# A change to a kernel

A Trainium2 kernel in raw Bass. Each change is traced through the code before it is run; then its result is given, and at the end why.

## The inputs

From the reference program:

~~~python
D_MODEL = 1024
BATCH = 1
SEQ = 256
DEPTH = 2
N_BRANCH = 4
HEAD_DIM = 64
BRANCH_WIDTH = D_MODEL // N_BRANCH
N_HEADS = BRANCH_WIDTH // HEAD_DIM
NORM_EPS = 1e-6
RW_DECAY_LORA = 64
RW_AAA_LORA = 64
RW_GATE_LORA = 128
RW_DECAY_SCALE = 0.606531
RW_LN_EPS = 64e-5
SB_BLOCK = 128
RET_CHUNK = 128
RET_GN_EPS = 1e-5
ROPE_BASE = 10000.0
CONV_WIDTH = 31
CONV_LN_EPS = 1e-5
D_FF = 2816
N_EXPERTS = 8
TOP_K = 2
D_FF_EXPERT = 1408
MOE_BLOCK = 256
RW_IN = 3 * BRANCH_WIDTH + RW_DECAY_LORA + RW_AAA_LORA + RW_GATE_LORA
SB_IN = 3 * BRANCH_WIDTH
RET_IN = 4 * BRANCH_WIDTH
CONV_IN = 2 * BRANCH_WIDTH
N_IN = RW_IN + SB_IN + RET_IN + CONV_IN
MIX_SPLITS = [RW_IN, RW_IN + SB_IN, RW_IN + SB_IN + RET_IN]
RW_SPLITS = [BRANCH_WIDTH, 2 * BRANCH_WIDTH, 3 * BRANCH_WIDTH,
             3 * BRANCH_WIDTH + RW_DECAY_LORA, 3 * BRANCH_WIDTH + RW_DECAY_LORA + RW_AAA_LORA]
RMS_EPS = 1e-6
ROPE_THETA = 500000.0
SSD_HEAD_DIM = 64
SSD_D_INNER = D_MODEL
SSD_GROUPS = 4
def setup_inputs(seed=0):
    out = dict(first_inputs(seed))
    for name, value in second_inputs(seed + 1).items():
        if name != "x":
            out[name + "_2"] = value
    return out
def setup_inputs(seed=0):
    import zlib
    import numpy as np
    out = dict(_drawn_inputs(seed))
    spreads = {}
    factors = {'rw_k_k': 3.319,
     'rw_ln_b': 8.0,
     'sb_q_norm': 2.706,
     'conv_b': 6.321,
     'conv_ln_b': 8.0,
     'even_conv_b_2': 6.727,
     'even_q_norm_2': 8.0,
     'even_k_norm_2': 8.0,
     'odd_norm_w_2': 6.285,
     'odd_q_norm_2': 8.0,
     'odd_k_norm_2': 8.0}
    for name, (base, spread) in spreads.items():
        noise = np.random.default_rng([zlib.crc32(name.encode()), seed]).standard_normal(out[name].shape)
        drawn = base * np.exp(spread * noise) if base else spread * noise
        out[name] = jnp.asarray(drawn.astype(out[name].dtype))
    for name, factor in factors.items():
        out[name] = (out[name] * factor).astype(out[name].dtype)
    return out
~~~

## The kernel

This version passes the check below. Parts that the changes do not touch are left out, as marked.

~~~python
import concourse.bass as bass
from concourse import mybir
from contextlib import ExitStack
from collections import namedtuple
import numpy as np
F = mybir.dt.float32
U32 = mybir.dt.uint32
I32 = mybir.dt.int32
R = mybir.dt.float32r
ALU = mybir.AluOpType
ACT = mybir.ActivationFunctionType
AX = mybir.AxisListType
# ... lines 13 to 128 left out
Load = namedtuple("Load", "src kt n turn place")
def piece_by_piece(w):
    fixed, experts = [], []
    for piece in loads(w)[0]:
        if piece.turn is None:
            fixed.append(piece.src[None])
        elif piece.turn == 0:
            experts.append(piece.src)
    def laid(pieces, n):
        out = np.zeros((n, len(pieces), 128, SLOT), np.float32)
        for j, z in enumerate(pieces):
# ... lines 140 to 146 left out
NARROW = 2
# ... lines 148 to 150 left out
def loads(w):
    out, at = [], {}
    def piece(name, j, src):
        at[name, j] = len(out)
        out.append(Load(src, src.shape[0] // 128, src.shape[1], None, sum(z.turn is None for z in out)))
    def expert_piece(name, j, W, r0, r1, c0, c1, turn):
        at[name, j] = len(out)
        out.append(Load(W[:, r0:r1, c0:c1], (r1 - r0) // 128, c1 - c0, turn, sum(z.turn == turn for z in out)))
    def cols(name, W, c0, c1):
        for j, c in enumerate(range(c0, c1, 256)):
            piece(name, j, W[:, c:min(c + 256, c1)])
    def mix(l):
        W = w["w_in"][l]
        cols(f"rw{l}", W, 0, 1024)
        cols(f"cf{l}", W, 2816, 3328)
        cols(f"sb{l}", W, 1024, 1792)
        cols(f"g3{l}", w["w_gate"][l, 3], 0, 1024)
# ... lines 168 to 248 left out
def build(nc, w, shapes, cst, par, xT, outT):
    ctx = ExitStack()
    with ctx:
        def sb(name, n, p=128, dt=F):
# ... lines 253 to 257 left out
        CT = {"c0": sb("c0", offsets(CONSTS["c0"])[1])}
        CT["c1"] = CT["c2"] = sb("c1", offsets(CONSTS["c1"])[1])
        P_ = sb("par", pn)
        X_ = sb("X", 2048)
        ring_at = nc.sbuf_base
        ring_ = sb("ring", RAW * SLOT)
        ring_lo = nc.alloc_sbuf_tensor_at("s_ring_lo", [128, RAW * SLOT], R, offset=ring_at)
        Hh_, Hl_, wh_ = (sb(k, n, dt=R) for k, n in (("Hh", 2048), ("Hl", 2048), ("wh", PARTS * SLOT)))
        R_ = sb("roots", 336)
        base = nc.sbuf_base
        A_ = sb("arena", ARENA)
        Z_ = nc.alloc_sbuf_tensor_at("s_arena_r", [128, ARENA], R, offset=base)
        B = [ctx.enter_context(nc.psum_tensor(f"b{i}", [128, 512], F)) for i in range(8)]
        LOADS, li = loads({k: np.broadcast_to(np.float32(0), n) for k, n in shapes.items()})
# ... lines 272 to 277 left out
        sems = {"PE": sem("tensor_done"), "V": sem("vector_done"), "A": sem("scalar_done"), "G": sem("gpsimd_done")}
# ... lines 279 to 330 left out
            at = ar.at
            return ar(*shape), Arena(at)(*shape, dt=R)
        def cut(P2, f):
            return tuple(f(z) for z in P2)
        def stt(e, out, a, s, b, o0, o1):
            return e.scalar_tensor_tensor(out=out, in0=a, scalar=s, in1=b, op0=o0, op1=o1)
        def ts(e, out, a, s1, s2, o0, o1=None):
            return e.tensor_scalar(out, a, s1, None, o0) if o1 is None else e.tensor_scalar(out, a, s1, s2, o0, o1)
        def tanh2(e, out, x, bias=0.0):
            return e.activation(out, x, ACT.Tanh, bias=bias, scale=0.5)
        def copy(e, out, x, scale=1.0):
            return e.activation(out, x, ACT.Copy, scale=scale)
        def exp(e, out, x, **k):
            return e.activation(out, x, ACT.Exp, **k)
        def root(e, x, y, a):
            ts(e, y.bitcast(I32), x.bitcast(I32), -0.5, 1595932665.0, MUL, ADD).then_inc(*up("V"))
            e.wait_ge(*now("V"))
            stt(e, a, y, -0.703952253, y, MUL, MUL).then_inc(*up("V"))
            e.wait_ge(*now("V"))
            e.tensor_tensor(a, a, x, MUL).then_inc(*up("V"))
            e.wait_ge(*now("V"))
            stt(e, y, a, 0.703952253 * 2.38924456, y, ADD, MUL).then_inc(*up("V"))
            e.wait_ge(*now("V"))
            stt(e, a, y, 0.375 ** 0.5, y, MUL, MUL).then_inc(*up("V"))
            e.wait_ge(*now("V"))
            e.tensor_tensor(a, a, x, MUL).then_inc(*up("V"))
            e.wait_ge(*now("V"))
            stt(e, a, a, -1.25 / 0.375 ** 0.5, a, ADD, MUL).then_inc(*up("V"))
            e.wait_ge(*now("V"))
            return stt(e, y, a, 1.875, y, ADD, MUL)
        def sums(e, cols_, tiles):
            for i in range(2):
                for j, s_ in enumerate(tiles):
                    last = mm(e, cols_[:, i, j, :], s_[:, 128 * i:128 * i + 128], c("blk")[:, 0:65:64], True)
            return last
        def spread(e, b, rs, js):
            for q, j in enumerate(js):
                for i in range(2):
                    for h in range(2):
                        last = mm(e, b[64 * h:64 * h + 64, T * q + 128 * i:T * q + 128 * i + 128],
                                  rs[:, i, j, h:h + 1].broadcast_to([128, 64]), ident, True)
            return last
        def factor_view(rs, n):
            return rs[1][:, 0:4 * n].rearrange("p (i j h) -> p i j h", i=2, h=2)
        def raw_of(i):
            s = i % RAW
            return ring_[:, s * SLOT:s * SLOT + LOADS[i].kt * LOADS[i].n]
        def parts_of(i):
            q, s = i % PARTS, i % RAW
            n = LOADS[i].kt * LOADS[i].n
            return wh_[:, q * SLOT:q * SLOT + n], ring_lo[:, s * SLOT:s * SLOT + n]
        def wts(i):
            return cut(parts_of(i), lambda z: z.rearrange("p (k n) -> p k n", k=LOADS[i].kt))
        def unsplit(e, i):
            e.wait_ge(landed[i % RAW], 16 * (i // RAW + 1))
            return raw_of(i).rearrange("p (k n) -> p k n", k=LOADS[i].kt)
        FIRST = li["xu", (0, 0, 1, 0)]
        HALVED = (0, 1, FIRST, li["exbc", 1])
        def in_halves(i, q, views):
            if i not in HALVED:
                return "%s", views
            n = LOADS[i].kt * LOADS[i].n // 2
            return "%s" if q else "%s half", [z[:, n * q:n * q + n] for z in views]
        def round_piece(e, i):
            if i == FIRST:
                e.wait_ge(expert_half, 16)
            else:
                e.wait_ge(landed[i % RAW], 16 * (i // RAW + 1))
            if i >= PARTS:
                e.wait_ge(*on("used", i - PARTS))
            for q in range(2 if i in HALVED else 1):
                if i == FIRST and q:
                    e.wait_ge(landed[i % RAW], 16 * (i // RAW + 1))
                round_part(e, i, q)
        def round_part(e, i, q):
            z, to = in_halves(i, q, (parts_of(i)[0], raw_of(i)))
            copy(e, to[0], to[1]).then_inc(*up("A", z % "hi", i))
        def pool_free(e):
            if now("G")[1]:
                e.wait_ge(*now("G"))
# ... lines 411 to 417 stand in the diff
            for q in range(2 if i in HALVED else 1):
                rest_part(e, i, q, engine)
        def rest_part(e, i, q, engine):
            hi, lo = parts_of(i)
            z, (l_, r_, h_) = in_halves(i, q, (lo, raw_of(i), hi))
            e.wait_ge(*on(z % "hi", i))
            e.tensor_tensor(l_, r_, h_.bitcast(F), SUB).then_inc(*up(engine, z % "lo", i))
        late_pieces = {li["xu", (0, 0, 1, h)] for h in range(2)}
        def rounds(e, i):
            for j in range(0 if i == 0 else i + AHEAD, min(i + AHEAD + 1, len(LOADS))):
                if j not in late_pieces and j not in unsplit_pieces:
                    round_piece(e, j)
        def rests(e, i):
            for j in range(0 if i == 0 else i + AHEAD, min(i + AHEAD + 1, len(LOADS))):
                if j not in pool_pieces and j not in late_pieces and j not in unsplit_pieces:
                    rest_piece(e, j, "V")
        def column_tile(e, i, b, rhs, q):
            wv, kt, n = wts(i), LOADS[i].kt, LOADS[i].n
            for k in range(kt):
                last = mm3(e, b[0:min(128, n - 128 * q), T * q:T * q + T], cut(wv, lambda z: z[:, k, 128 * q:128 * q + 128]),
                           cut(rhs, lambda z: z[:, k, :]), k == 0)
            return last
        def feature(e, i, b, rhs):
            e.wait_ge(*on("lo", i))
            for q in range(LOADS[i].n // 128):
                last = column_tile(e, i, b, rhs, q)
            last.then_inc(*up("PE", "used", i))
        def token(e, i, blk, b):
            wv, n = wts(i), LOADS[i].n
            if blk == 0:
                e.wait_ge(*on("lo", i))
            for k in range(8):
                last = mm3(e, b[:, 0:n], cut(H, lambda z: z[:, k, 128 * blk:128 * blk + 128]), cut(wv, lambda z: z[:, k, :]), k == 0)
            last.then_inc(*(up("PE", "used", i) if blk else up("PE", "half", i)))
        NORM_BANK = [B[4], B[4], B[4], B[4], B[3], B[0]]
        NORM_KEY = ["nm0", "nf0", "nm1", "nf1", "en", "on"]
        def x_done(n, j):
            return ("spread", 7, j) if n == 4 else ("added", n, j)
        def square(e, n, j):
            SQj = SQ[:, 2 * j:2 * j + 2, :]
            e.activation(SQj, X[:, 2 * j:2 * j + 2, :], ACT.Square).then_inc(*up("A", "square", n, j))
        def join_squares(e, n, j):
            e.wait_ge(*on("square", n, 0))
            e.wait_ge(*on("square", n, j))
            if j > 1:
                e.wait_ge(*on("joined", n, j - 1))
            e.tensor_tensor(SQ[:, 0:2, :], SQ[:, 0:2, :], SQ[:, 2 * j:2 * j + 2, :], ADD).then_inc(*up("V", "joined", n, j))
        def sum_squares(e, n, j):
            b = NORM_BANK[n]
            e.wait_ge(*on("square", n, j))
            if j == 0:
                e.wait_ge(*on("joined", n, 1 if n == 4 else 2))
            for i in range(2):
                for k in (2 * j, 2 * j + 1):
                    last = mm(e, b[:, 128 * i:128 * i + 128], SQ[:, k, 128 * i:128 * i + 128], c("ones"), k == 0 and i == 0)
            last.then_inc(*up("PE", "squares", n, j))
        def fill(e, b, n):
            for _ in range(n):
                mm(e, b[:, 0:128], c("ones"), ident, True)
        SUMMED = {4: (0, 2, 3)}
        def zeros_pe(e, b, n):
            e.wait_ge(warm, 1)
            for _ in range(n):
                mm(e, b[:, 0:128], WIDE[:, 0:128], WIDE[:, 0:128], True)
        def norm_pe(e, n):
            b, r = NORM_BANK[n], rt2[1][:, 0:2]
            e.wait_ge(*on("norm root", n))
            for i in range(2):
                last = mm(e, b[:, 128 * i:128 * i + 128], r[:, i:i + 1].broadcast_to([128, 128]), ident, True)
            last.then_inc(*up("PE", "norm wide", n))
        def begin_pe(e, n, pieces, between=None):
            for z, (i, b) in enumerate(pieces):
                wv = wts(i)
                e.wait_ge(*on("lo half" if i in HALVED else "lo", i))
                for k in range(8):
                    if i in HALVED and k == 4:
                        e.wait_ge(*on("lo", i))
                    if between and z == 0 and k == 2:
                        between()
                    if (z, k) == {0: (1, 2), 4: (1, 2), 2: (1, 0)}.get(n, (0, 7)):
# ... lines 498 to 552 left out
        def by_pairs(e, i, b, rhs, ready):
            wv = wts(i)
            e.wait_ge(*on("lo", i))
            for k in range(8):
                if k % 2 == 0:
                    e.wait_ge(*ready[k // 2])
                for q in range(LOADS[i].n // 128):
                    last = mm3(e, b[:, T * q:T * q + T], cut(wv, lambda z: z[:, k, 128 * q:128 * q + 128]), cut(rhs, lambda z: z[:, k, :]), k == q == 0)
            last.then_inc(*up("PE", "used", i))
        ar = Arena(0)
        pz = ar(8, T + 1)
        M = ar(8, T)
        merged = [ar(2, T) for _ in range(2)]
        own = ar.at
        MP = two_parts(Arena(own), 8, T)
        sq_qk, sq_v = ar(4, T), ar(2, T)
        sub1 = Arena(ar.at, ar.at + 1792)
        two_at = sub1.hi
        rqk, rv, rg = (Arena(two_at + o)(n, T) for o, n in ((0, 4), (4 * T, 2), (6 * T, 2)))
        cab = rqk
        sub2 = Arena(two_at + 4 * T, two_at + 8 * T)
        sub3 = Arena(two_at + 8 * T, two_at + 12 * T)
        rw = Arena(sub3.hi)
        rp = Arena(rw.lo)(8, T)
        Gm, Ym, AR = rw(2, 4, 256), rw(2, 4, 64), rw(2, 4, 2, 64)
        bz_at = rw.at
        rd = Arena(bz_at)(8, T)
        rw = Arena(bz_at + 8 * T)
        nb = rw(4)
        sig, aa, cum, kk, rtmp, bon, gg = (rw(2, T) for _ in range(7))
        Pp, Pi, Pm = rw(2, T), rw(2, T), rw(2, T)
        om, St = rw(2), rw(2, 128)
        la = Arena(rw.lo + 8 * T + 512)
        lw, lam, lg = la(256), la(256), la(256)
        pzf = pz.rearrange("p a b -> p (a b)")
        tok = [pzf[:, 512 * j:512 * j + 512].rearrange("p (a b) -> p a b", a=2) for j in range(3)]
        BV = [cum, sq_qk[:, 0:2, :], rqk[:, 0:2, :], cab[:, 0:2, :]]
        BP = [two_parts(Arena(at), 2, T) for at in (bz_at, sub1.lo, sub3.lo, sub2.lo)]
        s_tmp = Arena(sub1.lo)(4, T)
        s_w = [Arena(sub1.lo + 4 * T + 384 * m)(384) for m in range(2)]
        s_u = [s_tmp.rearrange("p a b -> p (a b)")[:, 512 * m:512 * m + 384] for m in range(2)]
        r_tm, r_t2 = (Arena(sub3.lo + 2 * T * m)(2, T) for m in range(2))
        r_u = [z.rearrange("p a b -> p (a b)")[:, 0:384] for z in (r_tm, r_t2)]
        c_up = Arena(sub2.lo)(2, 286)
        m3 = lambda z: z.rearrange("p a b c -> p (a b) c")
        h8 = lambda z: z.rearrange("p a b -> p (a b)").rearrange("p (a b) -> p a b", a=8)
        Xm, Tm, Am, Ym8 = h8(Arena(bz_at)(2, T)), h8(Pi), h8(Pm), m3(Ym)
        eight = lambda b: b[:, :].rearrange("p (a n) -> p a n", a=8)
        ch = lambda z: z.rearrange("p t (c n) -> p t c n", c=4)
        rtc = [z[:, 80:82] for z in rt_]
        def bank_of(u):
            return B[u] if u < 4 else B[u - 47] if u >= 47 else B[u % 2]
        def need_bank(e, l, u):
            if 4 <= u < 6:
                e.wait_ge(*on("ev", l, u - 4))
            elif 6 <= u < 47:
                e.wait_ge(*on("ev", l, u - 2))
            elif u in (47, 48):
                e.wait_ge(*on("ev", l, 46 if u == 47 else 45))
            elif u >= 49:
                e.wait_ge(*on("branch", l, 1))
        MERGES = [(i, u) for i in (1, 2, 0) for u in range(4)]
        def bulk_pe(e, l):
            def one(name, j, u):
                p = li[f"{name}{l}", j]
                need_bank(e, l, u)
                e.wait_ge(*on("lo", p))
                column_tile(e, p, bank_of(u), H, 0)
                yield
                column_tile(e, p, bank_of(u), H, 1).then_inc(*up("PE", "used", p))
            def tokens(name, j, u):
                p = li[f"{name}{l}", j]
                for i in range(2):
                    need_bank(e, l, u + i)
                    token(e, p, i, bank_of(u + i))
                    if i == 0:
                        yield
            def branch(i, j, f, b):
                p, j0 = (li[f"b{i}{l}", 0], 256 * f) if i == 3 else (li[f"b{i}{l}", f], 0)
                wv = wts(p)
                if j == 0:
                    e.wait_ge(*on("branch lo", l, i))
                e.wait_ge(*on("lo", p))
                for q in range(2):
                    for k in range(2):
                        last = mm3(e, b[:, T * q:T * q + T], cut(wv, lambda z: z[:, k, j0 + 128 * q:j0 + 128 * q + 128]),
                                   cut(BP[i], lambda z: z[:, k, :]), k == 0)
                return last
# ... lines 641 to 649 stand in the diff
                        last = mm(e, b[:, T * q:T * q + T], wv[:, k, 128 * q:128 * q + 128], M[:, k, :], k == 0)
# ... lines 651 to 656 stand in the diff
            for i in range(2):
                need_bank(e, l, 8 + i)
                for k in range(8):
                    last = mm(e, bank_of(8 + i)[:, 0:256], M[:, k, 128 * i:128 * i + 128], wv[:, k, :], k == 0)
# ... lines 661 to 667 stand in the diff
                if f == 0:
                    fill(e, bank_of(14), 11)
                last = branch(3, f, f, bank_of(14 + f))
                last.then_inc(*(up("PE", "used", li[f"b3{l}", 0]) if f == 3 else up("PE", "b3", l, f)))
                if f % 2:
                    yield
            for j in range(2):
                yield from one("rt", j, 18 + j)
                yield
            yield from tokens("rt", 2, 20)
            yield
            yield from one("rt", 3, 22)
            yield
            for n, (i, f) in enumerate(MERGES):
                yield from one(f"g{i}", f, 23 + 2 * n)
                need_bank(e, l, 24 + 2 * n)
                branch(i, f, f, bank_of(24 + 2 * n)).then_inc(*up("PE", "used", li[f"b{i}{l}", f]))
                yield
        def bulk_act(e, l):
            def out(name, j, u, dst):
                p = li[f"{name}{l}", j]
                rounds(e, p)
                yield
                e.wait_ge(*on("used", p))
                copy(e, dst, two(bank_of(u))).then_inc(*up("A", "ev", l, u))
            def tokens(name, j, u, dst):
                p = li[f"{name}{l}", j]
                rounds(e, p)
                for i in range(2):
                    if i:
                        yield
                    e.wait_ge(*on(("half", "used")[i], p))
                    copy(e, dst[:, i, :], bank_of(u + i)[:, 0:T]).then_inc(*up("A", "ev", l, u + i))
            def round_branch(i):
                e.wait_ge(*on("branch", l, i))
                copy(e, BP[i][0], BV[i]).then_inc(*up("A", "branch hi", l, i))
            for j in range(2):
                yield from out("cf", j, 4 + j, cab[:, 2 * j:2 * j + 2, :])
                yield
            for j in range(2):
                yield from out("sb", j, 6 + j, sq_qk[:, 2 * j:2 * j + 2, :])
                yield
            yield from tokens("sb", 2, 8, sq_v)
            yield
            for j in range(4):
                p = li[f"g3{l}", j]
                rounds(e, p)
                yield
                e.wait_ge(*on("used", p))
                tanh2(e, M[:, 2 * j:2 * j + 2, :], two(bank_of(10 + j))).then_inc(*up("A", "ev", l, 10 + j))
                yield
            round_branch(3)
            rounds(e, li[f"b3{l}", 0])
            yield
            yield
            e.wait_ge(*on("used", li[f"b3{l}", 0]))
            for j in range(2):
                yield from out("rt", j, 18 + j, rqk[:, 2 * j:2 * j + 2, :])
                yield
            yield from tokens("rt", 2, 20, rv)
            yield
            yield from out("rt", 3, 22, rg)
            yield
            for n, (i, f) in enumerate(MERGES):
                v, Mo = merged[n % 2], M[:, 2 * f:2 * f + 2, :]
                if f == 0:
                    round_branch(i)
                p = li[f"g{i}{l}", f]
                rounds(e, p)
                yield
                if n < 11:
                    rounds(e, p + 1)
                e.wait_ge(*on("used", p))
                if n >= 2:
                    e.wait_ge(*on("merged", l, n - 2))
                tanh2(e, v, two(bank_of(23 + 2 * n))).then_inc(*up("A", "ev", l, 23 + 2 * n))
                if i == 0:
                    e.wait_ge(*on("merged", l, n))
                    copy(e, MP[0][:, 2 * f:2 * f + 2, :], Mo, scale=0.5).then_inc(*up("A", "MP hi", l, f))
                if n == 11:
                    rounds(e, p + 1)
                yield
        def bulk_dve(e, l):
# ... lines 751 to 753 left out
            for name, n in (("cf", 2), ("sb", 3), ("g3", 4)):
# ... lines 755 to 760 left out
            for f in range(4):
                Mo = M[:, 2 * f:2 * f + 2, :]
                e.wait_ge(*(on("used", li[f"b3{l}", 0]) if f == 3 else on("b3", l, f)))
                stt(e, Mo, Mo, 1.0, two(bank_of(14 + f)), ADD, MUL).then_inc(*up("V", "ev", l, 14 + f))
# ... lines 765 to 770 left out
            for n, (i, f) in enumerate(MERGES):
# ... lines 772 to 781 left out
                stt(e, v, v, 1.0, two(bank_of(24 + 2 * n)), ADD, MUL).then_inc(*up("V", "ev", l, 24 + 2 * n))
# ... lines 783 to 875 left out
        def conf_pe(e, l):
# ... lines 877 to 905 left out
            for pair in range(2):
                e.wait_ge(*(on("ret out", l, 0) if pair else on("rotated", l, 2)))
                for k0, q0, at in ((0, 0, 0), (128, 128, 256)):
                    for m, rr in enumerate(HALVES):
# ... lines 910 to 916 left out
                for blk, at, n in ((0, 0, 256), (1, 128, 128)):
                    for m, rr in enumerate(HALVES):
# ... lines 919 to 922 left out
            yield from head_norm_pe(e, ("ret", l), rqk[:, 0:2, :], r_tm, rt_, b2, b)
# ... lines 924 to 949 left out
        def conf_dve(e, l):
# ... lines 951 to 998 left out
            for pair in range(2):
# ... lines 1000 to 1002 left out
                for m, bz_ in enumerate((b2, b)):
# ... lines 1004 to 1009 left out
            yield from head_norm_dve(e, ("ret", l), y, r_tm, rt_, b2, b, 1e-5)
# ... lines 1011 to 1041 left out
        def rwkv_pe(e, l):
# ... lines 1043 to 1073 left out
            for n, (s_, b) in enumerate(((v, b6), (sig, b7), (aa, b6))):
# ... lines 1075 to 1085 left out
            for q in range(4):
# ... lines 1087 to 1091 left out
                for h2 in range(2):
                    for s_, z in ((0, sig), (1, aa)):
                        for hh, rows in enumerate(HALVES):
# ... lines 1095 to 1119 left out
            for q in range(4):
# ... lines 1121 to 1128 left out
                if q:
# ... lines 1130 to 1132 left out
                    last.then_inc(*up("PE", "from state", l, q))
# ... lines 1134 to 1155 left out
            yield from head_norm_pe(e, ("rwkv", l), cum, rtmp, rt3, b6, b7)
# ... lines 1157 to 1216 left out
        def rwkv_dve(e, l):
# ... lines 1218 to 1308 left out
            for q in range(4):
                hs = HALVES[q % 2]
                W = rtmp[hs, 0, :]
                if q:
                    e.wait_ge(*on("from state", l, q))
# ... lines 1314 to 1328 left out
            yield from head_norm_dve(e, ("rwkv", l), cum, rtmp, rt3, b6, b7, 64e-5)
# ... lines 1330 to 1347 left out
        def mix_pe(e, l):
# ... lines 1349 to 1355 left out
            for j in range(4):
                need_bank(e, l, 47 + j)
# ... lines 1358 to 1530 left out
        def up_act(e, seq, ring, s, tmp, hid, before_hid):
# ... lines 1532 to 1534 left out
            m = LOADS[p].n // 128
# ... lines 1536 to 1549 left out
        def up_dve(e, seq, ring, s, tmp, hid, before_hid):
# ... lines 1551 to 1553 left out
            m = LOADS[p].n // 128
# ... lines 1555 to 1630 left out
        HALF = PACKED | {(NARROW, 0)}
# ... lines 1632 to 1635 left out
        unit = {x: t for t, x in enumerate(UNITS)}
        GROUP_OF = {p: g for g, ps in enumerate(GROUPS) for p in ps}
        half_units = [t for t, (p, ch, s) in enumerate(UNITS) if (p, s) in HALF]
# ... lines 1639 to 1652 left out
        def turn_jobs(p):
# ... lines 1654 to 1658 left out
            if p > DENSE:
                for s in range(SETS[p - 1]):
                    out[s if p < 8 else 4].append(("turn", p - 1, 2, s))
                for f, i in enumerate((7, 8, 9, 9) if p == 8 else (8, 9, 11, 12)):
                    out[i].append(("scatter", p - 1, f))
            if DENSE <= p < 8:
                for s in range(SETS[p]):
                    out[9 + s if p > DENSE else 11].append(("turn", p, 0, s))
                    out[15 if p == NARROW else 14 + s].append(("turn", p, 1, s))
# ... lines 1668 to 1673 left out
        def job_bank(job):
            if job[0] == "tokens":
                return B[6 + job[1]]
            return B[6] if job[0] in ("turn", "wide") or job[0] == "scatter" and job[1] == 7 and job[2] % 2 else B[7]
        def job_end(job):
            if job[0] == "turn" and job[1] == NARROW or job[0] == "gather" and job[1] == GROUP_OF[NARROW]:
                return {"turn": "hid hi", "gather": "slot hi"}[job[0]], *job[1:]
            return {"turn": "hid lo", "scatter": "spread", "gather": "slot lo", "place": "PT", "tokens": "token lo", "wide": "gates wide"}[job[0]], *job[1:]
# ... lines 1682 to 1800 left out
        def places_dve(e, g):
# ... lines 1802 to 1805 left out
            for blk in range(2):
                for n, p in enumerate(GROUPS[g]):
# ... lines 1808 to 1840 left out
        def gather_act(e, g, jj, b):
            n_ = PLACES[g]
            e.wait_ge(*on("gathered", g, jj))
            to = n_H if g == GROUP_OF[NARROW] else m_H[g % 2][0]
# ... lines 1845 to 1866 left out
        def turn_hidden_act(e, p, ch, s, b):
# ... lines 1868 to 1870 left out
            to = n_hid if p == NARROW else m_hid[s][0]
# ... lines 1872 to 1895 left out
        def expert_up_pe(e, p, ch, k, h):
            i = li["xu", (p, ch, k, h)]
            width, g = CHUNKS[ch][1], GROUP_OF[p]
            if p == NARROW:
# ... lines 1900 to 1903 left out
            if ch == 0 and k == 1:
                e.wait_ge(*on("slot hi" if p == NARROW else "slot lo", g, 2 * h + 1))
            for s in range(SETS[p]):
# ... lines 1907 to 1912 left out
                for kk in range(4):
                    if p == NARROW:
# ... lines 1915 to 1926 left out
        def expert_down_pe(e, p, half, j):
            i = li["xd", (p, half, j)]
            if p == NARROW:
# ... lines 1930 to 1933 left out
            for s in range(SETS[p]):
                b = down_bank(p, half, s)
                if half == 0:
                    e.wait_ge(*on("hid hi" if p == NARROW else "hid lo", p, j, s))
# ... lines 1938 to 1940 left out
                for k in range(4 * j, min(4 * j + 4, 11)):
                    if p == NARROW:
# ... lines 1943 to 2049 left out
        def moe_pe(e):
# ... lines 2051 to 2053 left out
            for p in range(9):
                jobs = turn_jobs(p)
                for i in range(STEPS):
# ... lines 2057 to 2061 left out
                    for job in jobs[i] if (p, i) != (8, 9) else ():
                        e.wait_ge(*on(*JOB_BEFORE[job]))
                        do = {"turn": turn_hidden_pe, "scatter": scatter_pe, "gather": gather_pe, "place": place_pe, "tokens": tokens_pe,
# ... lines 2065 to 2070 left out
        def moe_act(e):
# ... lines 2072 to 2076 left out
            for p in range(9):
                jobs = turn_jobs(p)
                for i in range(STEPS):
# ... lines 2080 to 2114 left out
                    for job in jobs[i]:
# ... lines 2116 to 2119 left out
                        elif job[0] == "turn":
# ... lines 2121 to 2148 left out
        def moe_dve(e):
# ... lines 2150 to 2154 left out
            for p in range(9):
# ... lines 2156 to 2158 left out
                for i in range(STEPS):
# ... lines 2160 to 2191 left out
                    for job in jobs[i]:
# ... lines 2193 to 2196 left out
                        elif job[0] == "turn":
# ... lines 2198 to 2207 left out
        def moe_pool(e):
            for p in range(8):
                for half in range(2 if p != NARROW else 0):
# ... lines 2211 to 2238 left out
        def turn_pe(e, name, n, b, tmps):
            for s in range(n + 1):
                if s:
# ... lines 2242 to 2246 left out
                    mm(e, b[:, 0:T], c("pp"), tmps[(s - 1) % 2][1], True).then_inc(*up("PE", "turn", name, s - 1))
                yield
        def turn_dve(e, name, n, b, tmps, raw):
            cos, sin, piece_ = {"even": (c("cpe"), c("spe"), "eqk"), "odd": (c("cp"), c("sp"), "oqk")}[name]
            gains = {"even": ("eqn", "ekn"), "odd": ("oqn", "okn")}[name]
            for s in range(n + 1):
# ... lines 2253 to 2260 left out
                if s:
                    e.wait_ge(*on("turn", name, s - 1))
# ... lines 2263 to 2265 left out
        def keys_pe(e, name, n, firsts):
            e.wait_ge(*on("factors", name))
            for k, j in enumerate(firsts):
# ... lines 2269 to 2272 left out
        def keys_dve(e, name, firsts, raw):
            for k, j in enumerate(firsts):
# ... lines 2275 to 2283 left out
        def attend_pe(e, name, cases, z):
            for t in range(len(cases) + 2):
# ... lines 2286 to 2304 left out
                if t >= 2:
                    case = cases[t - 2]
                    if name == "eo" and t in (2, 6):
                        for k, z_ in enumerate(v_in):
# ... lines 2309 to 2311 left out
                    for hh in range(2):
                        e.wait_ge(*on("weights by key", name, t - 2, hh))
                        e.wait_ge(*on("one over sum", name, t - 2, hh))
# ... lines 2315 to 2318 left out
                    for n, (val, at, w_, to) in enumerate(case.vals):
# ... lines 2320 to 2323 left out
        def attend_dve(e, name, cases, z):
            for t in range(len(cases) + 2):
                if t < len(cases):
                    case, m = cases[t], z.m[t % 2]
                    e.wait_ge(*on("scores", name, t))
                    for hh in range(2):
# ... lines 2330 to 2335 left out
                        for k, (at, n) in enumerate(case.sums):
# ... lines 2337 to 2352 left out
                if t < len(cases):
                    m = z.m[t % 2]
                    for hh in range(2):
                        e.wait_ge(*on("weights", name, t, hh))
                        e.reciprocal(m[:, 2, hh, :], m[:, 1, hh, :]).then_inc(*up("V", "one over sum", name, t, hh))
# ... lines 2358 to 2365 left out
        def attend_act(e, name, cases, z):
            for t in range(len(cases) + 2):
                if t < len(cases):
                    case, m = cases[t], z.m[t % 2]
                    for hh in range(2):
                        v = z.v[t % 2][hh]
                        e.wait_ge(*on("top", name, t, hh))
                        for k, (at, n) in enumerate(case.sums):
# ... lines 2374 to 2483 left out
        def dil_pe(e):
            for u, (name, j, i) in enumerate(DIL):
# ... lines 2486 to 2497 left out
                column_tile(e, p, b, H, 1).then_inc(*up("PE", "used", p))
# ... lines 2499 to 2503 left out
        def dil_act(e):
            for u, (name, j, i) in enumerate(DIL):
# ... lines 2506 to 2537 left out
        def dil_dve(e):
            for u, (name, j, i) in enumerate(DIL):
# ... lines 2540 to 2554 left out
        def ssd_pe(e):
# ... lines 2556 to 2565 left out
            for n, src in enumerate((dtT, cs)):
# ... lines 2567 to 2714 left out
        def even_out_pe(e):
            e.wait_ge(*on("attended", "eo", 5))
            e.wait_ge(*on("out", li["eg", 1]))
            yield from out_pe(e, "eo", even_part, 12, e_out)
# ... lines 2719 to 2882 left out
        def oddp_pe(e):
            for u, (name, j) in enumerate(ODDP[3:], 3):
# ... lines 2885 to 2900 left out
                    column_tile(e, p, b, H, 1).then_inc(*up("PE", "used", p))
# ... lines 2902 to 2906 left out
        def oddp_act(e):
            for u, (name, j) in enumerate(ODDP[3:], 3):
# ... lines 2909 to 2924 left out
        def oddp_dve(e):
            for u, (name, j) in enumerate(ODDP[3:], 3):
# ... lines 2927 to 2940 left out
        def odd_out_pe(e):
# ... lines 2942 to 2944 left out
            yield from out_pe(e, "oo", odd_part, 8, B[4:8])
# ... lines 2946 to 3009 left out
        def sync_program(e):
# ... lines 3011 to 3016 left out
            for i, piece in enumerate(LOADS):
                if i == 0:
                    continue
                if piece.turn is not None and piece.turn not in who:
                    e.wait_ge(*on("experts known"))
                    who[piece.turn] = e.value_load(m_int[0:1, RANK[piece.turn]:RANK[piece.turn] + 1], min_val=0, max_val=7)
# ... lines 3023 to 3038 left out
                if piece.turn is None:
                    src = fixed_w[piece.place]
                else:
                    src = expert_w[bass.ds(who[piece.turn], 1), piece.place].rearrange("x p n -> p (x n)")
# ... lines 3043 to 3064 left out
def kernel(**inputs):
    import concourse.bacc as _bacc
    from concourse.bass_utils import run_bass_kernel_spmd as _run
# ... lines 3068 to 3079 left out
~~~

## The check

Each version is built for the chip and then run in the instruction-level simulator with its race detector on. The run must end, and the outputs must be finite and agree with the reference within bounds. A version can fail by a data race, a semaphore race, a deadlock, NaN or inf, wrong values, a read of memory that it has not written, or a refusal by the build. The simulator fills memory that was never written with NaN and refuses most reads of bytes that still belong to an earlier tile.

## Change 1, to the kernel above

~~~diff
--- before.py
+++ after.py
@@ -411,7 +411,7 @@
         odd_late = [li["og", 2], li["og", 3]] + [li["oo.2", j] for j in range(4)]
         even_late = [li["eg", 0], li["eg", 1]] + [li["eo.2", j] for j in range(6)]
         pool_pieces = {li["xd", (p, half, 2)] for p in range(8) for half in range(2) if p != NARROW}
-        unsplit_pieces = {j for j, piece in enumerate(LOADS) if piece.turn == NARROW} | {li[f"sb{l}", j] for l in range(2) for j in range(3)}
+        unsplit_pieces = {j for j, piece in enumerate(LOADS) if piece.turn == NARROW} | {li[f"{name}{l}", j] for l in range(2) for name, n in (("sb", 3), ("g3", 4)) for j in range(n)}
         def rest_piece(e, i, engine):
             if engine == "G":
                 pool_free(e)
@@ -641,9 +641,9 @@
             for j in range(2):
                 yield from one("cf", j, 4 + j)
                 yield
-            for j in range(2):
-                p, b = li[f"sb{l}", j], bank_of(6 + j)
-                need_bank(e, l, 6 + j)
+            def plain(name, j, u):
+                p, b = li[f"{name}{l}", j], bank_of(u)
+                need_bank(e, l, u)
                 wv = unsplit(e, p)
                 for q in range(2):
                     for k in range(8):
@@ -651,6 +651,8 @@
                     if q == 0:
                         yield
                 last.then_inc(*up("PE", "used", p))
+            for j in range(2):
+                yield from plain("sb", j, 6 + j)
                 yield
             p = li[f"sb{l}", 2]
             wv = unsplit(e, p)
@@ -661,7 +663,7 @@
                 last.then_inc(*up("PE", "used" if i else "half", p))
                 yield
             for j in range(4):
-                yield from one("g3", j, 10 + j)
+                yield from plain("g3", j, 10 + j)
                 yield
             for f in range(4):
                 need_bank(e, l, 14 + f)
~~~

### Trace

1. The hunks, in order.
   - Hunk 1: `unsplit_pieces` gains `g3{l}` pieces 0..3 for both layers. This touches the ring slots, the `wh` slots and the keys "hi"/"lo".
   - Hunk 2: the inline `sb` loop becomes `plain(name, j, u)`, with `p`, `b`, `need_bank` and `unsplit` parameterised.
   - Hunk 3: the end of `plain` is `last.then_inc(*up("PE", "used", p))`, and the caller loops over `sb` with units 6 and 7, followed by a yield.
   - Hunk 4: the `g3` units 10..13 call `plain` instead of `one`. Weights now come from `ring_` in fp32, and the moving operand changes from the pair `H` to `M`.

2. Hunk 1: does any round or rest still touch a g3 piece? `rounds` and `rests` both test `j not in unsplit_pieces`, so neither produces "hi" or "lo" for g3. The printed consumer of that "lo" was `one`, and g3 no longer calls it. `round_piece` waits `on("used", i - PARTS)`, and `plain` still signals "used" for g3. The ring reload in `sync_program` is left out and cannot be checked.

3. Hunks 2 and 3: does sb keep its behaviour? For j=0, u=6: `need_bank` waits ev 4, `unsplit` waits `landed`, two q of eight k run with a yield after q=0, then "used" is signalled, then the caller yields. The order and the yields match the old loop, so sb is unchanged.

4. Hunk 4, operands: `wv` is [128, 8, 256] fp32 in SBUF, `M[:, k, :]` is [128, 256] fp32, and the output is `b[:, T*q:T*q+T]` of one bank, 512 fp32 columns over both q. The existing sb matmuls use the same dtypes and shapes. `M` holds the layer input as a single fp32 tensor at this point, since sb multiplies by it. Shape and dtype are legal.

5. Hunk 4, banks: units 10, 11, 12 and 13 use B[0], B[1], B[0] and B[1]. `need_bank` waits ev 8, 9, 10 and 11, each being the evacuation of the unit two earlier. The banks are safe.

6. Who writes `M` while g3 runs? In `bulk_act`, g3 piece j does `e.wait_ge(*on("used", p))` and then `tanh2(e, M[:, 2 * j:2 * j + 2, :], two(bank_of(10 + j)))`. The gate lands in the buffer that `plain` now reads. Previously g3 read `H`, so `M` was free once sb 2 had finished.

7. First trip, j=0: PE reads M[:, 0..7] into B[0] and signals "used" for g3,0. ScalarE waits for exactly that count, so its write of M[:, 0:2] follows piece 0's reads. No conflict here.

8. Second trip, j=1: PE runs `need_bank(e, l, 11)`, a wait for ev 9, which is the copy of the second sb token block and precedes the tanh in the ScalarE stream. `unsplit` adds only a DMA wait on `landed`. PE then reads M[:, 0, :] and M[:, 1, :] at q=0, and both again at q=1. ScalarE, released by "used" of g3,0, may write M[:, 0:2, :] during the reads at q=0. Is there a wait in either direction? ScalarE does not wait for "used" of g3,1 before tanh 0, and PE does not wait for ev 10 before unit 11. Between the halves `plain` has only a bare yield. The write and the reads at q=0 are unordered.

9. Middle trip, j=2: `need_bank` for unit 12 waits ev 10, the tanh of unit 10. PE therefore reads M[:, 0:2] after it has become the gate tanh, which is a certain wrong operand. Chunks 2:4 race against tanh 1. The last trip, j=3, waits ev 11: chunks 0:4 are gates and chunks 4:6 race against tanh 2.

10. Could `M` in `plain` name another buffer? The arena lines show one binding, `M = ar(8, T)`, and `bulk_act` and `bulk_pe` both close over it. Engines run in parallel and are ordered only by semaphores, as the Trainium skill's architecture page states, so nothing else separates the two accesses.

11. Weighing. Wrong gate values are certain at g3,2, yet the unordered pair of PE reading M[:, 0:2] for g3,1 and ScalarE writing it for g3,0 comes earlier, in layer 0, and needs no output comparison to be seen. A deadlock is not likely, since every wait printed for g3 retains a producer. The forecast is a data race on `M` in SBUF, reported ahead of the value mismatch.

Verdict before the run: it fails with a data race (chance of passing: 3 in 100).

### Result

The version failed with a data race.

~~~text
RaceCondition: Single-core race (core 0)
READ(s_arena) without proper synchronization with prior op WRITE(s_arena) which is Activation instruction #61, but this READ is only synchronized with Activation instructions through #60.
Prior Instruction I-17955 : ACT Activation wait:S[tensor_done]>=36 out=[dt.float32@s_arena_set+2056:[[24072, 128], [1, 512]]] in=[dt.float32@b0_set:[[512, 128], [1, 512]], 0, 0.5, 0] func=ActivationFunctionType.Tanh  update:S[scalar_done]++1
Current Instruction I-614 :  PE Matmult wait:S[weight_landed4]>=32 out=[dt.float32@b1_set:[[512, 128], [1, 256]]] in=[dt.float32@s_arena_set+2056:[[24072, 128], [1, 256]], dt.float32@s_ring_set+8192:[[12288, 128], [1, 128]]] start_tensor_calc=True stop_tensor_calc=True tile_size=(128, 128) tile_position=(0, 0) 
~~~

## Trying a fix

Step 8 found it: `s_arena` +2056 is `M`, Activation #61 is tanh 0 from b0, and PE I-614 is g3,1 into b1, after `weight_landed4` reaches 32. Gates 0 and 1 need other storage; gates 2 and 3 can stay in PSUM until g3,3 is used.

~~~diff
--- before.py
+++ after.py
@@ -717,5 +717,7 @@
                 yield
                 e.wait_ge(*on("used", p))
-                tanh2(e, M[:, 2 * j:2 * j + 2, :], two(bank_of(10 + j))).then_inc(*up("A", "ev", l, 10 + j))
+                for q in ((0,), (1,), (), (2, 3))[j]:
+                    gate = merged[q] if q < 2 else M[:, 2 * q:2 * q + 2, :]
+                    tanh2(e, gate, two(bank_of(10 + q))).then_inc(*up("A", "ev", l, 10 + q))
                 yield
             round_branch(3)
@@ -764,5 +766,5 @@
                 Mo = M[:, 2 * f:2 * f + 2, :]
                 e.wait_ge(*(on("used", li[f"b3{l}", 0]) if f == 3 else on("b3", l, f)))
-                stt(e, Mo, Mo, 1.0, two(bank_of(14 + f)), ADD, MUL).then_inc(*up("V", "ev", l, 14 + f))
+                stt(e, Mo, merged[f] if f < 2 else Mo, 1.0, two(bank_of(14 + f)), ADD, MUL).then_inc(*up("V", "ev", l, 14 + f))
                 if f % 2:
                     yield
~~~

Every write to `M` now follows "used" of g3,3. Unit 13 needs only ev 11, so holding units 12 and 13 in B[0] and B[1] adds no cycle. The first merge tanh follows "used" of b3, which follows ev 15, so both `merged` buffers have been read. The main risk is a left-out use of `merged`, or a left-out wait that assumes gate 2 comes earlier; the printed lines show neither. Chance of passing: 80 in 100.

The patched version passed the check.

The run confirms that the patch cures the race and that the outputs agree; it was not run on a chip. All four gate pieces still read `M` in fp32. It gives up the overlap of tanh 2 with g3,3's matmuls. "Every write to `M`" is too wide: the layer input is in `M` before g3 reads it. Of the gate tanhs, 0 and 1 keep their time and write `merged` instead, 2 was moved behind "used" of g3,3, and 3 already followed it. That no left-out use of `merged` conflicts with gates 0 and 1, and that no left-out wait needs gate 2 earlier, was a guess, which the pass supports.

## Why change 1 failed

An in-place result may replace its input only after the last reader of that input, and a wait on one piece's "used" covers no later piece. The Trainium skill's architecture page says engines run in parallel and synchronize only through semaphores, so on a chip too the read could meet the tanh's write. Before the change g3 read `H`, which these tanhs do not write. The second fault is one of value: a wait that orders a read after the overwrite removes the race and leaves a wrong operand.

The trace in hindsight. The forecast before the run was right. Step 8 decided it, and the message names the pair that it found. The second fault, in step 9, is gates read as input, certain at g3,2 because unit 12 waits `ev` 10. The failing run stopped before it. The patched version does not have it, since no gate is written to `M` before g3,3 is used. Step 2 left the ring reload in unprinted `sync_program` lines, and step 4's statement of what `M` holds was inferred from sb's use. The patched version reads `M` for all four gate pieces and its outputs agree, which supports that inference.

To carry over. When a loop's matmuls are switched to another input buffer, check whether the evacuation of an earlier trip writes that buffer; a wait on the earlier trip's "used" does not cover the later trips' reads.
